# A change to a kernel

A Trainium2 kernel in raw Bass. Each change is traced through the code before it is run; then its result is given, and at the end why.

## The inputs

From the reference program:

~~~python
D_MODEL = 1024
BATCH = 1
SEQ = 1024
DEPTH = 1
DEC_BATCH = 8
DEC_SEQ = 8
PAST_LEN = 8192
PAGE_SIZE = 128
D_MIX = D_MODEL
D_A = D_MIX // 2
D_B = D_MIX - D_A
HEAD_DIM = 128
N_HEADS_A = D_A // HEAD_DIM
CONV_W = 4
CHUNK = 64
POOL_WINDOWS = (2, 4, 8, 16)
N_POOL_GROUPS = len(POOL_WINDOWS)
POOL_GROUP_DIM = D_B // N_POOL_GROUPS
POOL_BUF = max(POOL_WINDOWS) - 1
N_EXPERT_GROUPS = 4
EXPERTS_PER_GROUP = 8
TOP_K_FINE = 2
D_EXPERT = D_MODEL // 4
ALPHA = (2.0 * DEPTH) ** 0.25
BETA_INIT = (8.0 * DEPTH) ** -0.25
LN_EPS = 1e-5
RMS_EPS = 1e-6
L2_EPS = 1e-6
COL_Q = 0
COL_K = D_A
COL_V = 2 * D_A
COL_Z = 3 * D_A
COL_B = 4 * D_A
COL_A = 4 * D_A + N_HEADS_A
COL_P = 4 * D_A + 2 * N_HEADS_A
D_IN_PROJ = COL_P + D_B
kernel_name = "hymba_gdn_pool_hiermoe_deepnorm_step"
_drawn_inputs = setup_inputs
def setup_inputs(seed: int = 0) -> dict:
    key = jax.random.key(seed)
    ks = jax.random.split(key, 24)
    nrm = lambda k, s, sc: jax.random.normal(k, s, jnp.float32) * sc
    G, E = N_EXPERT_GROUPS, EXPERTS_PER_GROUP
    dt = jnp.exp(jax.random.uniform(ks[6], (DEPTH, N_HEADS_A), minval=math.log(1e-3), maxval=math.log(1e-1)))
    return {
        "x_prompt": nrm(ks[0], (BATCH, SEQ, D_MODEL), 1.0),
        "x_sample": nrm(ks[1], (DEC_BATCH, DEC_SEQ, D_MODEL), 1.0),
        "state_delta": nrm(ks[2], (DEPTH, DEC_BATCH, N_HEADS_A, HEAD_DIM, HEAD_DIM), 0.5),
        "state_conv": nrm(ks[3], (DEPTH, DEC_BATCH, CONV_W - 1, 3 * D_A), 1.0),
        "state_pool": nrm(ks[4], (DEPTH, DEC_BATCH, POOL_BUF, D_B), 1.0),
        "w_in": nrm(ks[5], (DEPTH, D_MODEL, D_IN_PROJ), D_MODEL ** -0.5),
        "conv_w": nrm(ks[7], (DEPTH, CONV_W, 3 * D_A), CONV_W ** -0.5),
        "a_log": jnp.log(jax.random.uniform(ks[8], (DEPTH, N_HEADS_A), minval=1.0, maxval=16.0)),
        "dt_bias": dt + jnp.log(-jnp.expm1(-dt)),
        "gdn_norm_w": 1.0 + nrm(ks[9], (DEPTH, HEAD_DIM), 0.02),
        "pool_w": nrm(ks[10], (DEPTH, N_POOL_GROUPS, POOL_GROUP_DIM, POOL_GROUP_DIM), POOL_GROUP_DIM ** -0.5),
        "pool_scale": 1.0 + nrm(ks[11], (DEPTH, D_B), 0.02),
        "w_out": nrm(ks[12], (DEPTH, D_MIX, D_MODEL), BETA_INIT * D_MIX ** -0.5),
        "ln1_g": 1.0 + nrm(ks[13], (DEPTH, D_MODEL), 0.02),
        "ln1_b": nrm(ks[14], (DEPTH, D_MODEL), 0.02),
        "w_rg": nrm(ks[15], (DEPTH, D_MODEL, G), D_MODEL ** -0.5),
        "b_rg": nrm(ks[16], (DEPTH, G), 0.01),
        "w_re": nrm(ks[17], (DEPTH, D_MODEL, G * E), D_MODEL ** -0.5),
        "b_re": nrm(ks[18], (DEPTH, G * E), 0.01),
        "w_gate": nrm(ks[19], (DEPTH, G, E, D_MODEL, D_EXPERT), D_MODEL ** -0.5),
        "w_up": nrm(ks[20], (DEPTH, G, E, D_MODEL, D_EXPERT), D_MODEL ** -0.5),
        "w_down": nrm(ks[21], (DEPTH, G, E, D_EXPERT, D_MODEL), BETA_INIT * D_EXPERT ** -0.5),
        "ln2_g": 1.0 + nrm(ks[22], (DEPTH, D_MODEL), 0.02),
        "ln2_b": nrm(ks[23], (DEPTH, D_MODEL), 0.02),
    }
def setup_inputs(seed=0):
    import zlib
    import numpy as np
    out = dict(_drawn_inputs(seed))
    spreads = {}
    factors = {'gdn_norm_w': 19.269,
     'pool_scale': 22.415,
     'b_rg': 20.809,
     'b_re': 15.648,
     'ln2_g': 22.529,
     'ln2_b': 23.184}
    for name, (base, spread) in spreads.items():
        noise = np.random.default_rng([zlib.crc32(name.encode()), seed]).standard_normal(out[name].shape)
        drawn = base * np.exp(spread * noise) if base else spread * noise
        out[name] = __import__('jax').numpy.asarray(drawn.astype(out[name].dtype))
    for name, factor in factors.items():
        out[name] = (out[name] * factor).astype(out[name].dtype)
    return out
~~~

## The kernel

This version passes the check below. Parts that the changes do not touch are left out, as marked.

~~~python
from contextlib import ExitStack
import numpy as np
import concourse.bass as bass
from concourse import mybir
from concourse.bass import ds
F32 = mybir.dt.float32
I32 = mybir.dt.int32
ALU = mybir.AluOpType
ACT = mybir.ActivationFunctionType
AX = mybir.AxisListType
P = 128
D = 1024
KT = D // P
SEQ = 1024
NSEQ, DSEQ = 8, 8
NS = NSEQ * DSEQ
T = SEQ + NS
PT = SEQ // P
NT = PT + 1
TP = NT * P
H = 4
# ... lines 22 to 27 left out
G = 4
# ... lines 29 to 32 left out
EPG = 8
NE = G * EPG
FE = 256
# ... lines 36 to 41 left out
BAW = 32
BARANGES = [(0, 2 * P), (2 * P, 2 * P), (4 * P, 2 * P), (6 * P, T - 6 * P)]
SMALL = {"ccol": NCONV * NHIST, "pcol": G * NPOOL, "poolw": G * P, "wba": KT * BAW, "dtb": H, "alog": H, "gnw": 1}
SLOTS = TP
NLIST = NE + 1
CAP = 96
MAXOV = 22
GROUP = 4
CG = P // GROUP
SUB = 32
NB32 = PT * H
NPASS = NE // GROUP * (GROUP - 1)
# ... lines 54 to 60 left out
CONST = {}
def constants():
    i = np.arange(P)
    col, row = i[None, :], i[:, None]
# ... lines 65 to 94 left out
    at, cols = 0, []
# ... lines 96 to 100 left out
    return np.ascontiguousarray(np.concatenate(cols, axis=1))
# ... lines 102 to 105 left out
def build(nc, cst_d, empty_d, xt_d, wcol_d, small_d, x_d, xs_d, sdelta_d, sconv_d, spool_d, w_in_d, conv_w_d, a_log_d, dt_d, gnw_d, pool_w_d,
          pscale_d, w_out_d, ln1g_d, ln1b_d, wrg_d, brg_d, wre_d, bre_d, wgu_d, wdn_d, ln2g_d, ln2b_d,
          yp_o, ys_o, dp_o, dsm_o, tails_o, old_o, yb_d, h_d, y2_d, tab_d, xc_d, xct_d, a32_d, a8_d, xt8_d):
    pe, dve, act, pool, sp = nc.tensor, nc.vector, nc.scalar, nc.gpsimd, nc.sync
    whole = ExitStack()
    def sb(name, shape, dt=F32, ctx=whole):
        return ctx.enter_context(nc.sbuf_tensor(name, shape, dt))
# ... lines 113 to 128 left out
    def wait(e, semaphore, n):
        if not isinstance(n, int) or n > 0:
            e.wait_ge(semaphore, n)
# ... lines 132 to 135 left out
    with whole:
        nconst = sum(n for _, n in CONST.values())
        cst = sb("cst", [P, nconst])
        def C(name):
            at, n = CONST[name]
            return cst[:, at:at + n]
# ... lines 142 to 151 left out
        half = sb("half", [P, NT * H])
# ... lines 153 to 155 left out
        mhalf = sb("mhalf", [P, 16])
        base = sb("base", [P, NE])
        rows_of = qkvT[:, :, :, :].rearrange("p t c n -> p (t c n)")
        gates_of = szT[:, :, :, :].rearrange("p t h n -> p (t h n)")
        with ExitStack() as c1:
# ... lines 161 to 166 left out
            at, part = 0, {}
# ... lines 168 to 198 left out
            S = phase(c1)
# ... lines 200 to 227 left out
            with nc.Block() as block:
# ... lines 229 to 258 left out
                def _(e):
# ... lines 260 to 281 left out
                    def conv_pair(i):
                        wait(e, conv_done, 2 * i)
# ... lines 284 to 303 left out
                def _(e):
                    def project(par, n, maps=None):
                        e.wait_ge(w_in_sem[par], 16 * n + 16)
                        wait(e, proj_read[par], n)
                        for k in range(KT):
                            if isinstance(n, int) and n == 0 and par == 0:
                                e.wait_ge(xT_in[k], 16)
                            for bank, a in enumerate(range(0, T, PC)):
                                m = min(PC, T - a)
                                if maps and k == 0:
                                    e.wait_ge(yb_ready, 3 * maps - 2 + bank)
# ... lines 315 to 341 left out
                    def key_products(t):
                        e.wait_ge(conv_read, H)
                        e.wait_ge(rows_read, 2)
                        wait(e, kk_read, t - 1)
# ... lines 346 to 403 left out
                def _(e):
# ... lines 405 to 407 left out
                    def conv_copy(i, par):
                        e.wait_ge(proj_done[par], i + 1)
                        wait(e, conv_done, 2 * i + par - 1)
                        wait(e, tail_ready[par], i)
# ... lines 412 to 418 left out
                    def conv_silu(i, par):
# ... lines 420 to 422 left out
                        act.activation(qkvT[:, PT, c, 0:NS].rearrange("p (s t) -> p s t", t=DSEQ),
                                       cv[:, CH + SEQ:].rearrange("p (s c) -> p s c", c=CSEG)[:, :, 0:DSEQ],
                                       ACT.Silu).then_inc(conv_read, 1)
# ... lines 426 to 429 left out
                    def diagonal_blocks(t):
                        e.wait_ge(kk_done, t + 1)
                        bank = heads_of((pc, pd)[t % 2])
                        for r in range(P // SUB):
                            at = slice(r * SUB, (r + 1) * SUB)
# ... lines 435 to 447 left out
                    act.activation(ngc[:, :, :], sums, ACT.Copy, scale=-1.0).then_inc(gates_done, 1)
# ... lines 449 to 485 left out
                    def blocks_out():
                        e.wait_ge(x_inverted, 1)
                        for r in range(P // SUB):
                            at = slice(r * SUB, (r + 1) * SUB)
# ... lines 490 to 503 left out
                    for g in range(G):
# ... lines 505 to 516 left out
                        if g == 0:
# ... lines 518 to 521 left out
                            for r in range(P // SUB):
                                at = slice(r * SUB, (r + 1) * SUB)
# ... lines 524 to 541 left out
                def _(e):
# ... lines 543 to 547 left out
                    def convolve_one(i, par):
# ... lines 549 to 551 left out
                        wait(e, conv_read, c)
# ... lines 553 to 574 left out
                    def decay_blocks():
                        e.wait_ge(rows_done, 1)
                        half_n = NB32 // 2
                        for k, bank in enumerate((pc, pd)):
                            at = slice(k * half_n, (k + 1) * half_n)
# ... lines 580 to 591 left out
                    def norms():
                        e.wait_ge(kk_read, PT)
                        e.wait_ge(kk_done, NT)
                        bank = heads_of((pc, pd)[PT % 2])[0:NS, :, 0:NS]
# ... lines 596 to 647 left out
                    at = 2 * P + 3 * BAW
# ... lines 649 to 712 left out
        order = sb("order", [1, MAXOV, 2], I32, ctx=weights)
        novl = sb("novl", [1, 1], I32, ctx=weights)
        NA, ND, EARLY = 3, 2, 2
        GU, DN = KT * 2 * FE, FE // P * D
        def gu_of(ap):
            return ap.rearrange("p (k f) -> p k f", f=2 * FE)
        def dn_of(ap):
            return ap.rearrange("p (c d) -> p c d", d=D)
# ... lines 721 to 723 left out
        wgu_a = [gu_of(rows_of[:, NT * D:NT * D + GU])] + [gu_of(space[:, k * GU:(k + 1) * GU]) for k in range(2)]
        wgu_s = [gu_of(space[:, k * GU:(k + 1) * GU]) for k in range(2, 4)]
        wdn_a = [dn_of(space[:, 4 * GU + k * DN:4 * GU + (k + 1) * DN]) for k in range(NA)]
# ... lines 727 to 731 left out
        def gu_rows(expert):
            return wgu_d[ds(expert, 1)].rearrange("a p k f -> (a p) k f")
        def dn_rows(expert):
            return wdn_d[ds(expert, 1)].rearrange("a p c d -> (a p) c d")
# ... lines 736 to 745 left out
        def load_own_gu(q):
            sp.dma_start(gu_slot(q), gu_rows(own(q))).then_inc(gu_in(q), 16)
        def load_own_dn(q):
            sp.dma_start(wdn_a[q % NA], dn_rows(own(q))).then_inc(dn_a_in[q % NA], 16)
        def load_shared_gu(g):
            sp.dma_start(wgu_s[g % ND], gu_rows(shared(g))).then_inc(gu_s_in[g % ND], 16)
        def load_shared_dn(g):
            sp.dma_start(wdn_s[g % ND], dn_rows(shared(g))).then_inc(dn_s_in[g % ND], 16)
        with ExitStack() as c2:
# ... lines 755 to 779 left out
            spare = sb("spare", [P, 1], ctx=c2)
# ... lines 781 to 798 left out
            S = phase(c2)
# ... lines 800 to 836 left out
            def at(n):
# ... lines 838 to 840 left out
            with nc.Block() as block:
                @block.sync
                def _(e):
                    def load_yb(n):
                        sp.dma_start(ybt[n % 2], yb_d[:, :, at(n)].rearrange("g p t -> p g t")).then_inc(yb_in[n % 2], 16)
                    sp.dma_start(xt8[:, :, :].rearrange("p h i -> p (h i)"), xt8_d).then_inc(x8_in, 16)
                    for hh in range(H):
                        sp.dma_start(st_s[hh], sdelta_d[0, :, hh].rearrange("s d e -> d s e")).then_inc(sst_in, 16)
                    sp.dma_start(xct.rearrange("p n i -> p (n i)"), xct_d).then_inc(xc_in, 16)
                    sp.dma_start(xc.rearrange("p n i -> p (n i)"), xc_d).then_inc(xc_in, 16)
                    load_yb(0)
                    sp.dma_start(wout, w_out_d[0].rearrange("(k p) n -> p k n", p=P)).then_inc(wo_in, 16)
# ... lines 853 to 856 left out
                    def step(p, i, a, r):
# ... lines 858 to 871 left out
                        if a == SAMPLE:
                            e.wait_ge(ds_done, H)
                            sp.dma_start(xt[0:NS, :], xs_d.rearrange("s t d -> (s t) d")).then_inc(xt_in, 16)
# ... lines 875 to 878 left out
                        if a == LAST:
                            e.wait_ge(st_ready, NT)
                            sp.dma_start(dp_o[0, 0].rearrange("h d e -> d h e"), st).then_inc(delta_out, 16)
# ... lines 882 to 892 left out
                        elif r is not None:
                            e.wait_ge(norm_ready, r + 1)
                            sp.dma_start(xt[:, :], x_d[0, at(r + 1), :]).then_inc(xt_in, 16)
                            e.wait_ge(h_ready, r + 1)
                            sp.dma_start(h_d[at(r), :], h[:, :]).then_inc(h_out, 16)
# ... lines 898 to 902 left out
                def _(e):
# ... lines 904 to 906 left out
                    def scatter(r):
                        for k in range(2):
                            e.wait_ge(slot_ready, r + 1)
                            pool.indirect_dma_start(tab_d, bass.IndirectOffsetOnAxis(
                                ap=sloti[:, k, ORDER[r]:ORDER[r] + 1], axis=0), entry[:, k, ORDER[r], :], None,
                                bounds_check=NLIST * SLOTS - 1, oob_is_err=False).then_inc(listed, 16)
                    def step(p, i, a, r):
                        tri = C("tri_s") if p == SAMPLE else C("tri")
                        if p is not None:
                            wait(e, decay_sum, p)
                            pool.tensor_tensor(gtri, mid(tri, H), bc(gdec[:, ORDER[p], :], P), ALU.mult
                                               ).then_inc(gtri_ready, 1)
                        if p == 1:
                            e.dma_start(lng[:, :], ln1g_d.broadcast_to((P, D))).then_inc(ln_in, 16)
                            e.dma_start(lnb[:, :], ln1b_d.broadcast_to((P, D))).then_inc(ln_in, 16)
# ... lines 922 to 924 left out
                            e.dma_start(brt[:, G:], bre_d.broadcast_to((P, NE))).then_inc(wr_in, 16)
# ... lines 926 to 930 left out
                        if r is not None:
                            e.wait_ge(mv2, r + 1)
                            pool.tensor_tensor(rstd[:, :], mv[:, 1:2], mhalf[:, 0:1], ALU.pow).then_inc(rstd_ready, 1)
# ... lines 934 to 936 left out
                        if a is not None:
                            e.wait_ge(osum_ready, a + 1)
                            pool.tensor_tensor(ro[0:rows(a), :], osum[0:rows(a), :], mhalf[0:rows(a), 0:H], ALU.pow).then_inc(ro_ready, 1)
                        if p is not None:
                            e.wait_ge(exp_ready, p + 1)
                            pool.tensor_tensor(dT, dT, mid(tri, H), ALU.mult).then_inc(decay_ready, 1)
                            wait(e, o_done, p - 1)
# ... lines 944 to 954 left out
                def _(e):
# ... lines 956 to 988 left out
                    def sample_states(hh):
                        e.wait_ge(vseq_ready, hh + 1)
                        wait(e, ds_ready, hh)
# ... lines 992 to 1000 left out
                    def step(p, i, a, r):
                        whole_tile = i is not None and i != SAMPLE
                        if a is not None:
# ... lines 1004 to 1006 left out
                            else:
                                e.wait_ge(st_ready, a)
                                wait(e, ya_ready, a)
# ... lines 1010 to 1027 left out
                        if a is not None:
                            m = rows(a)
                            wait(e, mix_read, a)
# ... lines 1031 to 1042 left out
                        if p is not None:
                            e.wait_ge(gtri_ready, p + 1)
                            wait(e, vs_ready, p)
# ... lines 1046 to 1076 left out
                        if p is not None:
# ... lines 1078 to 1081 left out
                            wait(e, on_ready, p - 1)
# ... lines 1083 to 1121 left out
                def _(e):
                    def flat(a):
                        return a[:, :, :].rearrange("p h d -> p (h d)")
                    def step(p, i, a, r):
                        if a == SAMPLE:
                            e.wait_ge(ks_raw, 1)
                            act.activation(flat(kqs), b[3][:, :], ACT.Copy).then_inc(kqs_ready, 1)
                        if a is not None:
                            m = rows(a)
                            e.wait_ge(u_done, a + 1)
                            act.activation(flat(vn)[0:m], b[4][0:m, :], ACT.Copy).then_inc(vn_ready, 1)
                        if p is not None:
                            e.wait_ge(decay_sum, p + 1)
                            wait(e, kq_ready, p)
# ... lines 1136 to 1143 left out
                        if a is not None:
                            e.wait_ge(o_done, a + 1)
                            wait(e, osum1, a)
                            act.activation(sq[0:m, 0, :], b[5][0:m, :], ACT.Square).then_inc(osq_ready, 1)
                        if p is not None:
# ... lines 1149 to 1151 left out
                            wait(e, qsum1, p)
                            act.activation(sq[:, 1, :], b[4][:, :], ACT.Square).then_inc(sq_ready, 1)
                        if r is not None:
                            if r == 0:
                                e.wait_ge(state_out[1], 16)
                            if r == LAST:
                                e.wait_ge(h_ready, NT)
                                act.dma_start(h_d[at(r), :], h[:, :]).then_inc(h_last, 16)
# ... lines 1160 to 1172 left out
                def _(e):
# ... lines 1174 to 1187 left out
                    def split_values(hh):
                        e.wait_ge(vn_ready, 1)
                        wait(e, ds_done, hh)
# ... lines 1191 to 1244 left out
                    def take_mix(r):
                        e.wait_ge(mix_done, r + 1)
                        e.wait_ge(xt_in, 16 * r + 16)
                        for half in range(2):
# ... lines 1249 to 1251 left out
                            last.then_inc(mix_read if half else stat1, 1)
# ... lines 1253 to 1279 left out
                    def step(p, i, a, r):
# ... lines 1281 to 1325 left out
                        if a is not None:
                            e.wait_ge(osq_ready, a + 1)
                            wait(e, ro_ready, a)
# ... lines 1329 to 1382 left out
                        if r is not None:
                            e.wait_ge(lg_done, r + 1)
                            wait(e, gexp_ready, r)
                            if r >= 1:
                                place(r - 1)
                            dve.tensor_tensor(logits[:, :], b[1][:, 0:G + NE], brt[:, :], ALU.add).then_inc(lg_ready, 1)
                            e.wait_ge(lg_ready, r + 1)
                            choose(r)
                    steps(step)
                    e.wait_ge(fixed, 1)
                    place(LAST)
        with ExitStack() as c4:
            pr = range(2)
            def two(name, shape, dt=F32):
                return [sb(f"{name}{k}", shape, dt, ctx=c4) for k in pr]
            lst = sb("lst", [P, NPASS, 4], I32, ctx=c4)
            olst = sb("olst", [P, 4], I32, ctx=c4)
# ... lines 1400 to 1411 stand in the diff
            lst_in = [S(f"lst_in{g}") for g in range(NE // GROUP)]
            gathered, scattered = S2("gathered"), S2("scattered")
            xg_turned, xgT_ready, gu_done, silu_ready = (S(n) for n in ("xg_turned", "xgT_ready", "gu_done",
                                                                        "silu_ready"))
# ... lines 1416 to 1432 stand in the diff
                        e.wait_ge(dn_done, q - NA + 1)
                        load_own_dn(q)
                        g = (q + 1) // (GROUP - 1)
# ... lines 1436 to 1460 stand in the diff
                        wait(e, xg_turned, q - 1)
                        pool.indirect_dma_start(xg[q % 2][:, :], None, h_d,
                                                bass.IndirectOffsetOnAxis(ap=lst[:, q, 1:2], axis=0),
                                                bounds_check=TP - 1, oob_is_err=False).then_inc(gathered[q % 2], 16)
                    def scatter(q):
# ... lines 1466 to 1499 stand in the diff
                        wait(e, xgT_ready, 2 * i)
# ... lines 1501 to 1506 stand in the diff
                        for c in range(FE // P):
                            last = pe.transpose(b[4 + k][:, c * P:(c + 1) * P], ac[k][:, c * P:(c + 1) * P],
                                                C("ident"))
                        last.then_inc(ac_turned, 1)
                    def four(out, lhsT, mine, theirs, start, stop):
                        for j in range(GROUP):
                            at = slice(j * CG, (j + 1) * CG)
                            last = pe.matmul(out[at, :], lhsT[:, at], theirs if j == GROUP - 1 else mine,
                                             start=start, stop=stop)
                        return last
                    def gate_up(q):
                        k, g = q % 2, q // (GROUP - 1)
                        e.wait_ge(xgT_ready, 2 * q + 2)
                        e.wait_ge(gu_in(q), gu_count(q))
                        e.wait_ge(gu_s_in[g % ND], 16 * (g // ND) + 16)
                        for c in range(KT):
                            done = four(b[2 + k], xgT[k][:, c, :], gu_slot(q)[:, c, :], wgu_s[g % ND][:, c, :],
                                        c == 0, c == KT - 1)
                        done.then_inc(gu_done, 1)
                    def down(q):
                        k, g = q % 2, q // (GROUP - 1)
                        e.wait_ge(acT_ready, q + 1)
                        e.wait_ge(dn_a_in[q % NA], 16 * (q // NA) + 16)
                        e.wait_ge(dn_s_in[g % ND], 16 * (g // ND) + 16)
                        wait(e, yo_ready, 2 * q)
                        for half in range(2):
                            n = slice(half * 512, (half + 1) * 512)
                            for c in range(FE // P):
# ... lines 1535 to 1570 stand in the diff
                                   ).then_inc(xgT_ready, 1)
                def silu(e, i, k):
                    e.wait_ge(gu_done, i + 1)
                    act.activation(sg[k][:, :], b[2 + k][:, 0:FE], ACT.Silu).then_inc(silu_ready, 1)
                def ac_turned_s(e, i, k):
                    e.wait_ge(ac_turned, i + 1)
                    act.activation(acT[k][:, :, :].rearrange("p c t -> p (c t)"), b[4 + k][:, 0:FE], ACT.Copy
                                   ).then_inc(acT_ready, 1)
                def out_s(e, i, k):
                    e.wait_ge(dn_done, i + 1)
                    act.activation(yo[k][:, 0:512], b[6][:, :], ACT.Copy).then_inc(yo_ready, 1)
                @block.scalar
                def _(e):
                    seg = P - CG
                    for g in range(NE // GROUP):
                        mine = tab_d[GROUP * g * SLOTS:shared(g) * SLOTS, :].rearrange("(j s) c -> s j c", s=SLOTS)
                        theirs = tab_d[shared(g) * SLOTS:shared(g) * SLOTS + CAP, :].rearrange("(j s) c -> s j c", s=CG)
# ... lines 1588 to 1612 stand in the diff
                                    ).then_inc(xgT_ready, 1)
                def gate(e, i, k, entry):
                    e.wait_ge(silu_ready, i + 1)
                    dve.scalar_tensor_tensor(out=ac[k][:, :], in0=sg[k][:, :], scalar=entry.bitcast(F32),
                                             in1=b[2 + k][:, FE:], op0=ALU.mult, op1=ALU.mult).then_inc(ac_ready, 1)
                def out_v(e, i, k):
                    e.wait_ge(dn_done, i + 1)
                    dve.tensor_copy(yo[k][:, 512:], b[7][:, :]).then_inc(yo_ready, 1)
                def overflow_order(e):
                    chain = [0]
                    def link(ins):
                        chain[0] += 1
                        ins.then_inc(ochain, 1)
                        e.wait_ge(ochain, chain[0])
                    cnt = cumb[:, :]
                    link(dve.tensor_tensor(cnt, base[:, :], C("slot0"), ALU.subtract))
                    link(dve.memset(nov[:, :], 0.0))
                    for j in range(NT - 1):
                        link(dve.scalar_tensor_tensor(out=nov[:, :], in0=cnt, scalar=float(CAP + j * P), in1=nov[:, :],
                                                      op0=ALU.is_gt, op1=ALU.add))
                    src, dst = cuma, cumb
                    link(dve.tensor_copy(src[:, :], nov[:, :]))
                    for sh in (1, 2, 4, 8, 16):
                        dve.tensor_copy(dst[:, 0:sh], src[:, 0:sh])
                        link(dve.tensor_tensor(dst[:, sh:], src[:, sh:], src[:, 0:NE - sh], ALU.add))
                        src, dst = dst, src
                    link(dve.tensor_tensor(cmpm[:, :, :], mid(src[:, :], MAXOV), bc(C("rank"), NE), ALU.is_le))
                    link(dve.tensor_reduce(ove[:, :], cmpm[:, :, :], AX.X, ALU.add))
                    link(dve.tensor_tensor(cmpm[:, :, :], cmpm[:, :, :], mid(nov[:, :], MAXOV), ALU.mult))
                    link(dve.tensor_reduce(ovs[:, :], cmpm[:, :, :], AX.X, ALU.add))
                    link(dve.tensor_tensor(ovs[:, :], C("rank"), ovs[:, :], ALU.subtract))
                    link(dve.tensor_scalar(ovs[:, :], ovs[:, :], float(P), float(CAP), ALU.mult, ALU.add))
                    link(dve.scalar_tensor_tensor(out=ovs[:, :], in0=ove[:, :], scalar=float(SLOTS), in1=ovs[:, :],
                                                  op0=ALU.mult, op1=ALU.add))
                    link(dve.tensor_scalar(ovs[:, :], ovs[:, :], float(NE * SLOTS), None, ALU.min))
                    link(dve.tensor_scalar(ove[:, :], ove[:, :], float(NE - 1), None, ALU.min))
                    dve.tensor_copy(order[0:1, :, 0], ove[0:1, :])
                    dve.tensor_copy(order[0:1, :, 1], ovs[0:1, :])
# ... lines 1651 to 1678 stand in the diff
            pr = range(NB)
            def each(name, shape):
                return [sb(f"{name}{k}", shape, ctx=c5) for k in pr]
            picked, res = each("picked", [P, 2 * D]), each("res", [P, D])
            lng = sb("ln2g", [P, D], ctx=c5)
            lnb = sb("ln2b", [P, D], ctx=c5)
            stats, mv = each("stats2", [P, 2, 6]), each("mv2", [P, 2])
            rstd, shift = each("rstd2", [P, 1]), each("shift2", [P, 1])
            spare = sb("spare5", [P, 1], ctx=c5)
            ysum = [pb(f"ysum{k}", [P, D], c5) for k in pr]
            S = phase(c5)
            S2 = lambda n: [S(f"{n}{i}") for i in pr]
            ln_in, chn = S("ln2_in"), S("chn2")
            in_ready, summed, ysum_read, var_ready, rstd1, rstd_ready, norm_ready, g_ready, out_ready, stored = (
                S2(n) for n in ("in_ready", "summed", "ysum_read", "var_ready2", "rstd1", "rstd_ready2", "norm_ready2",
                                "g_ready2", "out_ready", "stored"))
            with nc.Block() as block:
                @block.sync
                def _(e):
                    y2_v = y2_d.rearrange("(t k) d -> t (k d)", k=2)
                    def load(i, k, m=P):
                        wait(e, summed[k], i)
                        sp.dma_start(picked[k][0:m, :], y2_v[ds((NB * i + k) * P, m), :]).then_inc(in_ready[k], 16)
                    load(0, 0)
                    load(0, 1)
                    sp.dma_start(lng[:, :], ln2g_d.broadcast_to((P, D))).then_inc(ln_in, 16)
                    sp.dma_start(lnb[:, :], ln2b_d.broadcast_to((P, D))).then_inc(ln_in, 16)
                    load(0, 2)
                    with e.Fori(1, NT // NB - 1) as i:
                        for k in pr:
                            load(i, k)
                    for k in pr:
                        load(NT // NB - 1, k, P if k < NB - 1 else NS)
                    for k in pr:
                        e.wait_ge(stored[k], 16 * (NT // NB))
                def done(i, k):
                    return hres[:, ds(NB * i + k, 1), :].rearrange("p a d -> p (a d)")
                def rounds(e, step):
                    def body(i):
                        for k in pr:
                            step(i, k)
                    turns(e, NT // NB, body)
                @block.gpsimd
                def _(e):
                    e.wait_ge(ln_in, 32)
                    def step(i, k):
                        e.wait_ge(var_ready[k], i + 1)
                        pool.tensor_tensor(rstd[k][:, :], mv[k][:, 1:2], mhalf[:, 0:1], ALU.pow).then_inc(rstd1[k], 1)
# ... lines 1727 to 1729 left out
                    def add_bias(i, k):
                        e.wait_ge(g_ready[k], i + 1)
                        pool.tensor_tensor(done(i, k), done(i, k), lnb[:, :], ALU.add).then_inc(out_ready[k], 1)
# ... lines 1733 to 1741 left out
                def _(e):
                    def step(i, k):
                        e.wait_ge(in_ready[k], 16 * i + 16)
                        wait(e, ysum_read[k], i)
                        for half in range(2):
                            for pick in range(2):
                                at = pick * D + half * 512
                                last = pe.matmul(ysum[k][:, half * 512:(half + 1) * 512], C("ident"),
                                                 picked[k][:, at:at + 512], start=(pick == 0), stop=(pick == 1))
# ... lines 1751 to 1753 left out
                def _(e):
                    def step(i, k):
                        e.wait_ge(rstd_ready[k], i + 1)
                        act.activation(done(i, k), res[k][:, :], ACT.Identity, scale=rstd[k][:, :],
                                       bias=shift[k][:, :]).then_inc(norm_ready[k], 1)
                    def store(i, k):
                        e.wait_ge(out_ready[k], i + 1)
                        act.dma_start(yp_o[0, ds((NB * i + k) * P, P), :], done(i, k)).then_inc(stored[k], 16)
# ... lines 1762 to 1772 left out
                def _(e):
                    def front(i, k):
                        at = (NB * i + k) * 2
                        ln = [0]
                        def link(ins):
                            ln[0] += 1
                            ins.then_inc(chn, 1)
                            e.wait_ge(chn, at + ln[0])
                        e.wait_ge(summed[k], i + 1)
                        wait(e, norm_ready[k], i)
                        r = res[k][:, :]
                        dve.scalar_tensor_tensor(out=r, in0=done(i, k), scalar=ALPHA, in1=ysum[k][:, :],
                                                 op0=ALU.mult, op1=ALU.add).then_inc(ysum_read[k], 1)
                        e.wait_ge(ysum_read[k], i + 1)
                        for half in range(2):
                            last = dve.bn_stats(stats[k][:, half, :], r[:, half * 512:(half + 1) * 512])
                        link(last)
                        dve.memset(spare[:, :], 0.0)
# ... lines 1791 to 1794 left out
                    def scale(i, k):
# ... lines 1796 to 1798 left out
                        dve.tensor_tensor(done(i, k), done(i, k), lng[:, :], ALU.mult).then_inc(g_ready[k], 1)
# ... lines 1800 to 1810 left out
OUTPUTS = [(1, SEQ, D), (NSEQ, DSEQ, D), (1, 1, H, HD, HD), (1, NSEQ, H, HD, HD),
# ... lines 1812 to 1814 left out
def keys_first(a):
    return np.concatenate([a[:, DA:2 * DA], a[:, 0:DA], a[:, 2 * DA:]], axis=1)
# ... lines 1817 to 1873 left out
~~~

## The check

Each version is built for the chip and then run in the instruction-level simulator with its race detector on. The run must end, and the outputs must be finite and agree with the reference within bounds. A version can fail by a data race, a semaphore race, a deadlock, NaN or inf, wrong values, a read of memory that it has not written, or a refusal by the build. The simulator fills memory that was never written with NaN and refuses most reads of bytes that still belong to an earlier tile.

## Change 1, to the kernel above

~~~diff
--- before.py
+++ after.py
@@ -1400,12 +1400,17 @@
             xg, xgT = two("xg", [P, D]), two("xgT", [P, KT, P])
             sg, ac, acT = two("sg", [P, FE]), two("ac", [P, FE]), two("acT", [P, FE // P, P])
             yo = two("yo", [P, D])
-            spare = sb("spare4", [P, 2], ctx=c4)
             b = [pb(f"e{i}", [P, 512], c4) for i in range(8)]
             S = phase(c4)
             S2 = lambda n: [S(f"{n}{i}") for i in pr]
-            cleared, carried, hres_in = S("cleared"), S("carried"), S("hres_in")
+            cleared, hres_in = S("cleared"), S("hres_in")
             ochain, order_ready = S("ochain"), S("order_ready")
+            wgu_o = gu_of(rows_of[:, 0:GU])
+            wdn_o = dn_of(rows_of[:, GU:GU + DN])
+            xg_o, yo_o, xgT_o = (rows_of[:, GU + DN + k * D:GU + DN + (k + 1) * D] for k in range(3))
+            xgT_o = xgT_o.rearrange("p (c t) -> p c t", t=P)
+            sg_o, ac_o = (rows_of[:, NT * D + GU + k * FE:NT * D + GU + (k + 1) * FE] for k in range(2))
+            acT_o = gates_of[:, ND * DN:ND * DN + FE].rearrange("p (c t) -> p c t", t=P)
             nov, cuma, cumb = (sb(n, [P, NE], ctx=c4) for n in ("nov", "cuma", "cumb"))
             cmpm = sb("cmpm", [P, MAXOV, NE], ctx=c4)
             ove, ovs = sb("ove", [P, MAXOV], ctx=c4), sb("ovs", [P, MAXOV], ctx=c4)
@@ -1416,17 +1421,40 @@
             ac_ready, ac_turned, acT_ready, dn_done = (S(n) for n in ("ac_ready", "ac_turned", "acT_ready",
                                                                       "dn_done"))
             yo_ready = S("yo_ready")
-            ov_in, ov_gathered, ov_scattered = S("ov_in"), S("ov_gathered"), S("ov_scattered")
+            ov_in, ov_listed, ov_gathered, ov_scattered = (S(n) for n in ("ov_in", "ov_listed", "ov_gathered",
+                                                                          "ov_scattered"))
+            ov_turned, ov_xT_ready, ov_gu_done, ov_silu = (S(n) for n in ("ov_turned", "ov_xT_ready", "ov_gu_done",
+                                                                          "ov_silu"))
+            ov_ac_ready, ov_ac_turned, ov_acT_ready, ov_dn_done, ov_yo_ready, ov_cleared = (S(n) for n in (
+                "ov_ac_ready", "ov_ac_turned", "ov_acT_ready", "ov_dn_done", "ov_yo_ready", "ov_cleared"))
             last = NPASS - 1
+            QO = 6
+            def landed(q):
+                return (ov_scattered, 16) if q == 0 else (scattered[q % 2], 16 * ((q + 1) // 2))
+            def yo_free(e, q):
+                if q >= 2:
+                    semaphore, n = landed(q - 2)
+                    e.wait_ge(semaphore, n)
             def overflow(e, body):
                 e.wait_ge(order_ready, 1)
                 more = e.value_load(novl[0:1, 0:1], min_val=0, max_val=MAXOV)
                 with e.Fori(0, more) as q:
-                    body(q, q + NPASS)
+                    body(q)
             with nc.Block() as block:
                 @block.sync
                 def _(e):
+                    def body(q):
+                        expert = e.value_load(order[0:1, ds(q, 1), 0], min_val=0, max_val=NE - 1)
+                        row = e.value_load(order[0:1, ds(q, 1), 1], min_val=0, max_val=NE * SLOTS)
+                        e.wait_ge(ov_scattered, 16 * q + 16)
+                        sp.dma_start(olst[:, :], tab_d[ds(row, P), :]).then_inc(ov_listed, 16)
+                        e.wait_ge(ov_dn_done, q + 1)
+                        sp.dma_start(wgu_o, gu_rows(expert)).then_inc(ov_in, 16)
+                        sp.dma_start(wdn_o, dn_rows(expert)).then_inc(ov_in, 16)
                     for q in range(NA, NPASS):
+                        if q == QO:
+                            e.wait_ge(gu_done, EARLY)
+                            overflow(e, body)
                         if q >= EARLY + NA:
                             e.wait_ge(gu_done, q - NA + 1)
                             load_own_gu(q)
@@ -1436,25 +1464,16 @@
                         if q % (GROUP - 1) == GROUP - 2 and g < NE // GROUP:
                             load_shared_gu(g)
                             load_shared_dn(g)
+                    more = e.value_load(novl[0:1, 0:1], min_val=0, max_val=MAXOV)
+                    e.wait_ge(ov_scattered, more * 16 + 16)
                     for t in range(NT):
                         sp.dma_start(hres[:, t, :], h_d[t * P:(t + 1) * P, :]).then_inc(hres_in, 16)
-                    def body(q, i):
-                        expert = e.value_load(order[0:1, ds(q, 1), 0], min_val=0, max_val=NE - 1)
-                        row = e.value_load(order[0:1, ds(q, 1), 1], min_val=0, max_val=NE * SLOTS)
-                        e.wait_ge(dn_done, i)
-                        sp.dma_start(wgu_a[0], gu_rows(expert)).then_inc(ov_in, 16)
-                        sp.dma_start(wdn_a[0], dn_rows(expert)).then_inc(ov_in, 16)
-                        e.wait_ge(ov_scattered, 16 * q + 16)
-                        sp.dma_start(olst[:, :], tab_d[ds(row, P), :]).then_inc(ov_in, 16)
-                    overflow(e, body)
                     e.wait_ge(hres_in, 16 * NT)
                 @block.gpsimd
                 def _(e):
                     for k in pr:
                         pool.memset(xg[k][:, :], 0.0).then_inc(cleared, 1)
                     e.wait_ge(cleared, 2)
-                    def carry_wait(c):
-                        pool.tensor_tensor(spare[:, c:c + 1], mhalf[:, 0:1], mhalf[:, 0:1], ALU.mult).then_inc(carried, 1)
                     def gather(q):
                         if q % (GROUP - 1) == 0:
                             e.wait_ge(lst_in[q // (GROUP - 1)], 32)
@@ -1466,34 +1485,34 @@
                         e.wait_ge(yo_ready, 2 * q + 2)
                         pool.indirect_dma_start(y2_d, bass.IndirectOffsetOnAxis(ap=lst[:, q, 0:1], axis=0),
                                                 yo[q % 2][:, :], None, bounds_check=2 * TP - 1, oob_is_err=False
-                                                ).then_inc(ov_scattered if q == last else scattered[q % 2], 16)
+                                                ).then_inc(landed(q)[0], 16)
+                    def body(q):
+                        e.wait_ge(ov_scattered, 16 * q + 16)
+                        e.wait_ge(ov_listed, 16 * q + 16)
+                        pool.indirect_dma_start(xg_o, None, h_d,
+                                                bass.IndirectOffsetOnAxis(ap=olst[:, 1:2], axis=0),
+                                                bounds_check=TP - 1, oob_is_err=False).then_inc(ov_gathered, 16)
+                        e.wait_ge(ov_yo_ready, 2 * q + 2)
+                        pool.indirect_dma_start(y2_d, bass.IndirectOffsetOnAxis(ap=olst[:, 0:1], axis=0),
+                                                yo_o, None, bounds_check=2 * TP - 1, oob_is_err=False
+                                                ).then_inc(ov_scattered, 16)
                     for q in range(3):
                         gather(q)
                     for q in range(NPASS):
+                        if q == EARLY:
+                            e.wait_ge(gu_done, EARLY)
+                            pool.memset(xg_o, 0.0).then_inc(ov_cleared, 1)
+                            e.wait_ge(ov_cleared, 1)
                         if q + 3 < NPASS:
                             gather(q + 3)
+                        if q == QO - 1:
+                            overflow(e, body)
                         if q >= 1:
                             scatter(q - 1)
-                    carry_wait(0)
-                    carry_wait(1)
                     scatter(last)
-                    def body(q, i):
-                        e.wait_ge(carried, 2 * q + 2)
-                        e.wait_ge(ov_in, 48 * q + 48)
-                        carry_wait(0)
-                        pool.indirect_dma_start(xg[0][:, :], None, h_d,
-                                                bass.IndirectOffsetOnAxis(ap=olst[:, 1:2], axis=0),
-                                                bounds_check=TP - 1, oob_is_err=False).then_inc(ov_gathered, 16)
-                        e.wait_ge(yo_ready, 2 * i + 2)
-                        carry_wait(1)
-                        pool.indirect_dma_start(y2_d, bass.IndirectOffsetOnAxis(ap=olst[:, 0:1], axis=0),
-                                                yo[0][:, :], None, bounds_check=2 * TP - 1, oob_is_err=False
-                                                ).then_inc(ov_scattered, 16)
-                    overflow(e, body)
-                    more = e.value_load(novl[0:1, 0:1], min_val=0, max_val=MAXOV)
-                    for k in pr:
-                        e.wait_ge(scattered[k], 16 * ((last - 1 - k) // 2 + 1))
-                    e.wait_ge(ov_scattered, more * 16 + 16)
+                    for q in range(last - 1, last + 1):
+                        semaphore, n = landed(q)
+                        e.wait_ge(semaphore, n)
                 @block.tensor
                 def _(e):
                     def turn_x(i, k):
@@ -1501,6 +1520,8 @@
                         for c in range(KT):
                             bank, at = b[c // H], (c % H) * P
                             last = pe.transpose(bank[:, at:at + P], xg[k][:, c * P:(c + 1) * P], C("ident"))
+                            if i == 1 and c == 0:
+                                last.then_inc(ov_dn_done, 1)
                         last.then_inc(xg_turned, 1)
                     def turn_ac(i, k):
                         e.wait_ge(ac_ready, i + 1)
@@ -1535,36 +1556,45 @@
                                 done = four(b[6 + half], acT[k][:, c, :], wdn_a[q % NA][:, c, n],
                                             wdn_s[g % ND][:, c, n], c == 0, c == FE // P - 1)
                         done.then_inc(dn_done, 1)
+                    def body(q):
+                        e.wait_ge(xgT_ready, 2 * QO + 4)
+                        e.wait_ge(ov_gathered, 16 * q + 16)
+                        for c in range(KT):
+                            bank, at = b[c // H], (c % H) * P
+                            done = pe.transpose(bank[:, at:at + P], xg_o[:, c * P:(c + 1) * P], C("ident"))
+                        done.then_inc(ov_turned, 1)
+                        e.wait_ge(ov_xT_ready, 2 * q + 2)
+                        e.wait_ge(ov_in, 32 * q + 32)
+                        for c in range(KT):
+                            done = pe.matmul(b[2][:, :], xgT_o[:, c, :], wgu_o[:, c, :], start=(c == 0),
+                                             stop=(c == KT - 1))
+                        done.then_inc(ov_gu_done, 1)
+                        e.wait_ge(ov_ac_ready, q + 1)
+                        for c in range(FE // P):
+                            done = pe.transpose(b[4][:, c * P:(c + 1) * P], ac_o[:, c * P:(c + 1) * P], C("ident"))
+                        done.then_inc(ov_ac_turned, 1)
+                        e.wait_ge(ov_acT_ready, q + 1)
+                        e.wait_ge(yo_ready, 2 * QO - 2)
+                        for half in range(2):
+                            for c in range(FE // P):
+                                done = pe.matmul(b[6 + half][:, :], acT_o[:, c, :],
+                                                 wdn_o[:, c, half * 512:(half + 1) * 512],
+                                                 start=(c == 0), stop=(c == FE // P - 1))
+                        done.then_inc(ov_dn_done, 1)
+                        e.wait_ge(ov_yo_ready, 2 * q + 2)
                     e.wait_ge(gathered[0], 16)
                     turn_x(0, 0)
                     for q in range(NPASS):
                         if q + 1 < NPASS:
                             e.wait_ge(gathered[(q + 1) % 2], 16 * ((q + 1) // 2) + 16)
                             turn_x(q + 1, (q + 1) % 2)
+                        if q == QO:
+                            overflow(e, body)
                         gate_up(q)
                         if q >= 1:
                             down(q - 1)
                         turn_ac(q, q % 2)
                     down(NPASS - 1)
-                    def body(q, i):
-                        e.wait_ge(ov_gathered, 16 * q + 16)
-                        turn_x(i, 0)
-                        e.wait_ge(xgT_ready, 2 * i + 2)
-                        e.wait_ge(ov_in, 48 * q + 48)
-                        for c in range(KT):
-                            done = pe.matmul(b[2][:, :], xgT[0][:, c, :], wgu_a[0][:, c, :], start=(c == 0),
-                                             stop=(c == KT - 1))
-                        done.then_inc(gu_done, 1)
-                        turn_ac(i, 0)
-                        e.wait_ge(acT_ready, i + 1)
-                        e.wait_ge(yo_ready, 2 * i)
-                        for half in range(2):
-                            for c in range(FE // P):
-                                done = pe.matmul(b[6 + half][:, :], acT[0][:, c, :],
-                                                 wdn_a[0][:, c, half * 512:(half + 1) * 512],
-                                                 start=(c == 0), stop=(c == FE // P - 1))
-                        done.then_inc(dn_done, 1)
-                    overflow(e, body)
                 def x_turned_s(e, i, k):
                     e.wait_ge(xg_turned, i + 1)
                     act.activation(xgT[k][:, 0:H, :].rearrange("p c t -> p (c t)"), b[0][:, :], ACT.Copy
@@ -1588,25 +1618,31 @@
                         at = slice((GROUP - 1) * g, (GROUP - 1) * (g + 1))
                         act.dma_start(lst[0:seg, at, :], mine[0:seg, :, :]).then_inc(lst_in[g], 16)
                         act.dma_start(lst[seg:, at, :], theirs).then_inc(lst_in[g], 16)
+                    def body(q):
+                        e.wait_ge(ov_turned, q + 1)
+                        act.activation(xgT_o[:, 0:H, :].rearrange("p c t -> p (c t)"), b[0][:, :], ACT.Copy
+                                       ).then_inc(ov_xT_ready, 1)
+                        e.wait_ge(ov_gu_done, q + 1)
+                        act.activation(sg_o, b[2][:, 0:FE], ACT.Silu).then_inc(ov_silu, 1)
+                        e.wait_ge(ov_ac_turned, q + 1)
+                        act.activation(acT_o.rearrange("p c t -> p (c t)"), b[4][:, 0:FE], ACT.Copy
+                                       ).then_inc(ov_acT_ready, 1)
+                        e.wait_ge(ov_scattered, 16 * q + 16)
+                        e.wait_ge(ov_dn_done, q + 2)
+                        act.activation(yo_o[:, 0:512], b[6][:, :], ACT.Copy).then_inc(ov_yo_ready, 1)
                     x_turned_s(e, 0, 0)
                     for q in range(NPASS):
                         if q + 1 < NPASS:
                             x_turned_s(e, q + 1, (q + 1) % 2)
+                        if q == QO:
+                            overflow(e, body)
                         silu(e, q, q % 2)
                         if q >= 1:
-                            wait(e, scattered[(q - 1) % 2], 16 * ((q - 1) // 2))
+                            yo_free(e, q - 1)
                             out_s(e, q - 1, (q - 1) % 2)
                         ac_turned_s(e, q, q % 2)
-                    e.wait_ge(scattered[last % 2], 16 * (last // 2))
+                    yo_free(e, last)
                     out_s(e, last, last % 2)
-                    def body(q, i):
-                        x_turned_s(e, i, 0)
-                        silu(e, i, 0)
-                        ac_turned_s(e, i, 0)
-                        e.wait_ge(ov_scattered, 16 * q + 16)
-                        out_s(e, i, 0)
-                    e.wait_ge(scattered[0], 16 * (NPASS // 2))
-                    overflow(e, body)
                 def x_turned_v(e, i, k):
                     e.wait_ge(xg_turned, i + 1)
                     dve.tensor_copy(xgT[k][:, H:, :].rearrange("p c t -> p (c t)"), b[1][:, :]
@@ -1651,28 +1687,31 @@
                     dve.tensor_copy(novl[0:1, :], src[0:1, NE - 1:NE]).then_inc(order_ready, 1)
                 @block.vector
                 def _(e):
+                    def body(q):
+                        e.wait_ge(ov_turned, q + 1)
+                        dve.tensor_copy(xgT_o[:, H:, :].rearrange("p c t -> p (c t)"), b[1][:, :]
+                                        ).then_inc(ov_xT_ready, 1)
+                        e.wait_ge(ov_silu, q + 1)
+                        dve.scalar_tensor_tensor(out=ac_o, in0=sg_o, scalar=olst[:, 2:3].bitcast(F32),
+                                                 in1=b[2][:, FE:], op0=ALU.mult, op1=ALU.mult).then_inc(ov_ac_ready, 1)
+                        e.wait_ge(ov_scattered, 16 * q + 16)
+                        e.wait_ge(ov_dn_done, q + 2)
+                        dve.tensor_copy(yo_o[:, 512:], b[7][:, :]).then_inc(ov_yo_ready, 1)
+                    overflow_order(e)
                     x_turned_v(e, 0, 0)
                     for q in range(NPASS):
-                        if q == NA:
-                            overflow_order(e)
                         if q + 1 < NPASS:
                             x_turned_v(e, q + 1, (q + 1) % 2)
+                        if q == QO:
+                            overflow(e, body)
                         if q % (GROUP - 1) == 0:
                             e.wait_ge(lst_in[q // (GROUP - 1)], 32)
                         gate(e, q, q % 2, lst[:, q, 2:3])
                         if q >= 1:
-                            wait(e, scattered[(q - 1) % 2], 16 * ((q - 1) // 2))
+                            yo_free(e, q - 1)
                             out_v(e, q - 1, (q - 1) % 2)
-                    e.wait_ge(scattered[last % 2], 16 * (last // 2))
+                    yo_free(e, last)
                     out_v(e, last, last % 2)
-                    def body(q, i):
-                        x_turned_v(e, i, 0)
-                        e.wait_ge(ov_in, 48 * q + 48)
-                        gate(e, i, 0, olst[:, 2:3])
-                        e.wait_ge(ov_scattered, 16 * q + 16)
-                        out_v(e, i, 0)
-                    e.wait_ge(scattered[0], 16 * (NPASS // 2))
-                    overflow(e, body)
         weights.close()
         with ExitStack() as c5:
             NB = 3
~~~

### Trace

1. Hunks in order.
- Buffers: `spare4` goes, and so does the semaphore `carried`. New views are `wgu_o`, `wdn_o`, `xg_o`, `yo_o`, `xgT_o`, `sg_o`, `ac_o` in `rows_of`, and `acT_o` in `gates_of`.
- Semaphores: eleven `ov_*` names are added. `landed`, `yo_free` and `QO = 6` appear, and `body` now takes only `q`.
- SP: the overflow body runs at q == 6, and the `hres` loads move behind a wait on `ov_scattered`.
- Pool: `xg_o` is cleared at q == 2, overflow runs at q == 5 before `scatter(4)`, and scatter 0 (no longer the last) counts on `ov_scattered`.
- PE: `ov_dn_done` gets one increment in `turn_x(1)`. The overflow body sits before `gate_up(6)` and uses banks 0, 1, 2, 4, 6, 7.
- ACT and DVE: the bodies move to q == 6, and `overflow_order` moves to the start of DVE.

2. Layout. GU = 8·512 = 4096, DN = 2·1024 = 2048, NT·D = 9216. `wgu_o` is 0–4096, `wdn_o` 4096–6144, `xg_o` 6144–7168, `yo_o` 7168–8192, `xgT_o` 8192–9216. `wgu_a[0]` holds 9216–13312, and `sg_o`, `ac_o` take 13312–13824. With nine tiles, twelve 128-channel blocks and 128 columns, `rows_of` has 13824 columns, an exact fit. `acT_o` is 4096–4352 of `gates_of`, which by the same reading has 4608. None of the eight overlaps another. The declarations of these tensors, of `wdn_s` and of `hres` are left out.

3. Who used those bytes earlier in this block? `gu_slot` is left out, but loads skip q < EARLY + NA = 5 with NA = 3 regular slots, so two early slots exist somewhere. If they occupy 0–8192, passes 0 and 1 read them. SP does `e.wait_ge(gu_done, EARLY)` before its body, and Pool does the same before `pool.memset(xg_o, 0.0)`. `gu_done` 2 is set by the last matmul of `gate_up(1)`, and the Trainium skill's TensorE page says matmuls complete in program order. `yo_o` and `xgT_o` are written only after PE overflow work that follows `gate_up(5)`. That use is covered.

4. `order` and `novl`: `overflow_order` reads `base` and constants only, both from before the block, and chains its steps through `ochain`. All five engines wait on `order_ready` in `overflow` before `value_load`. Moving it to the front of DVE delays `x_turned_v(0)` but waits on no other engine.

5. Does any engine stall before the overflow point?
- Pool at q = 2 waits `gu_done` 2. PE reaches `gate_up(1)` with gathers 0–2 issued up front. Pool at q = 1 needs `yo_ready` 2 from `down(0)`, which follows `gate_up(1)`. Met.
- Pool at q = 5 issues `gather(8)`, needing `xg_turned` 7 from `turn_x(6)`, which PE does at q = 5.
- PE at q = 6 needs `gathered` of pass 7, issued by Pool at q = 4.
- SP through q = 5 waits at most `gu_done` 3 and `dn_done` 3, and has loaded pass 5's own weights and shared group 1 by then, all that PE needs up to `gate_up(5)` and `down(4)`.
- ACT and DVE have finished `out(4)`: `yo_free(4)` asks `scattered[0] >= 16`, from `scatter(2)` at Pool q = 3.
No cycle.

6. Overflow handshake, trip q = 0. SP waits `ov_scattered` 16, which is scatter 0 (Pool q = 1), and starts `olst`. It then waits `ov_dn_done` 1, given by `turn_x(1)`, and loads weights, bringing `ov_in` to 32. Pool waits `ov_scattered` 16 and `ov_listed` 16 and gathers. PE waits `xgT_ready` 16 (passes 0–7, two each) and `ov_gathered` 16, then transposes. ACT and DVE give `ov_xT_ready` 2, PE takes `ov_in` 32, and on to `ov_gu_done`, `ov_silu`, `ov_ac_ready`, `ov_ac_turned`, `ov_acT_ready`. PE then waits `yo_ready` 10, gives `ov_dn_done` 2, and ACT and DVE wait q + 2 = 2 and give `ov_yo_ready` 2. The scatter makes `ov_scattered` 32. A middle trip q = 5 needs 96, 96, 192 and `ov_dn_done` 6, then 7; the last allowed trip, 21, leaves 368 = 22·16 + 16. The counts agree.

7. Could a wait be met by the wrong increment? `ov_in` counts two DMAs together, but PE wants the full 32q + 32, and SP adds more only after `ov_dn_done` q + 2. `ov_listed` advances only after the previous scatter landed. `ov_scattered` is shared by scatter 0 and the overflow, yet Pool waits for 16 before its first overflow DMA. ACT's and DVE's `yo_free(2)` wait precedes their bodies, whose `ov_yo_ready` gates the next increment. One DMA is in flight per value.

8. `landed`: even q gives 2 → 16, 4 → 32, 22 → 176; odd gives 1 → 16, 3 → 32, 23 → 192. Scatters 2, 4…22 are eleven, 1, 3…23 are twelve. Each matches. At the end Pool waits passes 22 and 23, and SP waits `more * 16 + 16`.

9. PSUM banks. Banks 0 and 1: `xgT_ready` 16 covers pass 7's copies. Bank 2: last used by pass 4, whose gate PE saw through `ac_ready` in `turn_ac(4)`. Bank 4: pass 4's copy gave `acT_ready` 5, taken in `down(4)`. Banks 6 and 7: `yo_ready` 10 covers `out(4)`. On leaving, PE has waited `ov_xT_ready`, `ov_ac_ready`, `ov_acT_ready` and `ov_yo_ready`, so `gate_up(6)`, `turn_ac(6)`, `down(5)` and `turn_x(8)` follow every overflow read. Banks 3 and 5, pass 5's, stay untouched.

10. SBUF reuse between trips. `xg_o` is regathered after `ov_scattered`. `wgu_o` and `wdn_o` reload after `ov_dn_done`. `sg_o` is rewritten after the next `ov_gu_done`, behind PE's `ov_ac_ready`. `ac_o` follows the next `ov_silu`. `yo_o` waits for its scatter. Does DVE read `olst` unordered, now that its direct wait is gone? The chain `ov_silu` ← `ov_gu_done` ← `ov_gathered` ← Pool's `ov_listed` wait orders it.

11. First reads. `xg_o` is cleared in full and waited on `ov_cleared`, so skipped gather rows are zeros. The other new buffers are written whole before use; `spare4` is used only in removed `carry_wait` lines. DVE's gate reads one PSUM operand, matmul outputs are 512 columns, and Pool touches SBUF only.

12. `hres` against the overlay, which bites if it occupies 0–9216. With `more = 0` the wait is just 16, met before the memset of `xg_o`. But SP has passed `dn_done` 21 at q = 23, and pass 20 needs a gather issued after the `ov_cleared` wait, so the memset is ordered. With `more > 0` the final scatter follows all matmul reads and yo copies.

13. The last overflow scatter may still be in flight beside `scatter(4)` into `y2_d`. They carry different list entries, with row `CAP + j*P` upward for the overflow, so the rows are disjoint; `scatter(4)` after the loop likewise.

14. Weighing. No fault is found on the printed lines. The riskiest access is the overlay of weights and `xg_o` on `rows_of` while passes still run; `e.wait_ge(gu_done, EARLY)` closes its start and `e.wait_ge(ov_scattered, more * 16 + 16)` its end. The residue is the left-out slot definitions. The forecast is that the version should pass.

Verdict before the run: it passes the check (chance of passing: 84 in 100).

### Result

The version passed the check.

## Why change 1 passed

A near version failed with a data race:

~~~text
RaceCondition: Single-core race (core 0)
WRITE(yo0) without proper synchronization with prior op READ(yo0) that updates scattered0 to 16, but this WRITE only waited on scattered0 >= 0 since its last clear or decrement (21 increments before that are not counted). The prior op is SDMA packets on SWDGE queue 0 (qPoolDynamic) engines 0,1,2,3,4,5,6,7,8,9,10,11,12,13,14,15 (#33 on engine 0).
[cut]
~~~

From that version to this one:

~~~diff
--- before.py
+++ after.py
@@ -1431,5 +1431,5 @@
             QO = 6
             def landed(q):
-                return (ov_scattered, 16) if q == 0 else (scattered[q % 2], 16 * ((q - 1) // 2 + q % 2))
+                return (ov_scattered, 16) if q == 0 else (scattered[q % 2], 16 * ((q + 1) // 2))
             def yo_free(e, q):
                 if q >= 2:
~~~

The easiest place to break is the count that frees a `yo` buffer. Scatter 0 now increments `ov_scattered`, so `scattered[0]` counts only passes 2, 4, … 22, while `scattered[1]` counts 1, 3, … 23. The target after scatter q is therefore 16·(q//2) for even q from 2 and 16·((q + 1)//2) for odd q. `16 * ((q + 1) // 2)` gives both: 2 → 16, 4 → 32, 22 → 176, and 1 → 16, 23 → 192.

The near version's `16 * ((q - 1) // 2 + q % 2)` agrees for odd q (1 → 16, 3 → 32) but is one scatter short for even q: 2 → 0, 4 → 16, 22 → 160. `yo_free(e, 4)` then waits for `scattered[0]` ≥ 0, which orders nothing, while `scatter(2)` may still be reading `yo[0]`. The message fits: a read of `yo0` that brings `scattered0` to 16, and a write that waited only for 0. It does not name the writer; pass 4's `out_s` or `out_v` is likely, since `yo_free(e, 6)` would have waited for 16.

The deciding rule comes from the code's increments. The Trainium skill's DMA page adds that only the full 16 of a DMA means its data has landed.

On a chip. No chip run of this version is shown, and a pass in the simulator leaves that open.

The trace in hindsight. The forecast was right. Step 8 decided it: it ran `landed` for both parities and matched eleven even and twelve odd scatters, the count on which the near version failed. Step 7 added that pass 2's buffer is freed through `ov_scattered`.

Step 12 is false in "met before the memset of `xg_o`": scatter 0 is issued at q = 1, but Pool waits only for `gu_done` before the memset, so its landing is not ordered. The step's `dn_done` 21 argument does not need that claim.

Step 11's "so skipped gather rows are zeros" holds only for the first trip: `xg_o` is cleared once, so a row skipped in a later trip keeps what an earlier trip left there. That is still written memory, so the step's point about first reads stands. Step 7's closing "One DMA is in flight per value" overlooks `ov_in`, which has two loads in flight at once; PE's wait for the full 32q + 32 is what covers them.

Step 3 guessed at the early slots, and step 5's shared group 1 load is not printed. The simulator's pass settles both for this run, as it does the `hres` overlay doubt.

To carry over. When one DMA of a series is moved to another semaphore, recount each parity's wait target from the increments that remain, starting with the first buffer reuse, where a target of 0 waits for nothing.
